# A change to a kernel

A Trainium2 kernel in raw Bass. Each change is traced through the code before it is run; then its result is given, and at the end why.

## The inputs

From the reference program:

~~~python
D_MODEL = 1024
BATCH = 1
SEQ = 256
DEPTH = 1
HA_HEADS = 8
HA_DK = 128
HA_DV = 128
CHUNK = 64
LRU_WIDTH = 1024
LRU_HEADS = 4
LRU_BLOCK = LRU_WIDTH // LRU_HEADS
CONV_WIDTH = 4
RG_C = 8.0
N_EXPERTS = 32
TOP_K = 4
D_FF = 1024
SWIGLU_LIMIT = 7.0
SWIGLU_ALPHA = 1.702
EPS = 1e-5
_IN_SIZES = (HA_HEADS * HA_DK, HA_HEADS * HA_DK, HA_HEADS * HA_DV, HA_HEADS * HA_DV,
             LRU_WIDTH, LRU_WIDTH, D_MODEL, D_MODEL)
IN_COLS = sum(_IN_SIZES)
kernel_name = "hgrn2_rglru_gated_merge_moe_block"
_drawn_inputs = setup_inputs
def setup_inputs(seed: int = 0) -> dict:
    key = jax.random.key(seed)
    ks = jax.random.split(key, 24)
    f32 = jnp.float32
    HK = HA_HEADS * HA_DK
    HV = HA_HEADS * HA_DV
    def nrm(k, shape, scale):
        return jax.random.normal(k, shape, f32) * scale
    a0 = jax.random.uniform(ks[11], (DEPTH, LRU_WIDTH), f32, 0.9, 0.999)
    s0 = a0 ** (1.0 / RG_C)
    lru_lambda = jnp.log(s0) - jnp.log1p(-s0)
    return {
        "x": nrm(ks[0], (BATCH, SEQ, D_MODEL), 1.0),
        "norm_mix": 1.0 + nrm(ks[1], (DEPTH, D_MODEL), 0.02),
        "w_in": nrm(ks[2], (DEPTH, D_MODEL, IN_COLS), D_MODEL ** -0.5),
        "lb_raw": nrm(ks[3], (DEPTH + 1, HK), 0.1),
        "gn_w": 1.0 + nrm(ks[4], (DEPTH, HV), 0.02),
        "conv_w": nrm(ks[5], (DEPTH, CONV_WIDTH, LRU_WIDTH), CONV_WIDTH ** -0.5),
        "conv_b": nrm(ks[6], (DEPTH, LRU_WIDTH), 0.01),
        "w_rg_a": nrm(ks[7], (DEPTH, LRU_HEADS, LRU_BLOCK, LRU_BLOCK), LRU_BLOCK ** -0.5),
        "b_rg_a": nrm(ks[8], (DEPTH, LRU_WIDTH), 0.01),
        "w_rg_x": nrm(ks[9], (DEPTH, LRU_HEADS, LRU_BLOCK, LRU_BLOCK), LRU_BLOCK ** -0.5),
        "b_rg_x": nrm(ks[10], (DEPTH, LRU_WIDTH), 0.01),
        "lru_lambda": lru_lambda,
        "w_proj_a": nrm(ks[12], (DEPTH, HV, D_MODEL), HV ** -0.5),
        "w_proj_b": nrm(ks[13], (DEPTH, LRU_WIDTH, D_MODEL), LRU_WIDTH ** -0.5),
        "w_out": nrm(ks[14], (DEPTH, D_MODEL, D_MODEL), D_MODEL ** -0.5),
        "norm_ffn": 1.0 + nrm(ks[15], (DEPTH, D_MODEL), 0.02),
        "w_router": nrm(ks[16], (DEPTH, D_MODEL, N_EXPERTS), D_MODEL ** -0.5),
        "b_router": nrm(ks[17], (DEPTH, N_EXPERTS), 0.01),
        "w_gu": nrm(ks[18], (DEPTH, N_EXPERTS, D_MODEL, 2 * D_FF), D_MODEL ** -0.5),
        "b_gu": nrm(ks[19], (DEPTH, N_EXPERTS, 2 * D_FF), 0.01),
        "w_down": nrm(ks[20], (DEPTH, N_EXPERTS, D_FF, D_MODEL), D_FF ** -0.5),
        "b_down": nrm(ks[21], (DEPTH, N_EXPERTS, D_MODEL), 0.01),
        "norm_final": 1.0 + nrm(ks[22], (D_MODEL,), 0.02),
    }
def setup_inputs(seed=0):
    import zlib
    import numpy as np
    out = dict(_drawn_inputs(seed))
    spreads = {}
    factors = {'lb_raw': 4.677,
     'gn_w': 2.864,
     'b_rg_a': 26.421,
     'b_rg_x': 22.068,
     'b_gu': 8.0,
     'b_down': 8.0,
     'norm_final': 7.979}
    for name, (base, spread) in spreads.items():
        noise = np.random.default_rng([zlib.crc32(name.encode()), seed]).standard_normal(out[name].shape)
        drawn = base * np.exp(spread * noise) if base else spread * noise
        out[name] = __import__('jax').numpy.asarray(drawn.astype(out[name].dtype))
    for name, factor in factors.items():
        out[name] = (out[name] * factor).astype(out[name].dtype)
    return out
~~~

## The kernel

This version passes the check below. Parts that the changes do not touch are left out, as marked.

~~~python
from contextlib import ExitStack
import numpy as np
import concourse.bass as bass
from concourse import mybir
P = 128
D = 1024
T = 256
TA = T // P
KC = D // P
HEADS = 8
CH = 64
NCH = T // CH
LH = 4
LB = 2
NE = 32
TOPK = 4
SLOTS = 64
PASSES = T // SLOTS
LIMIT = 7.0
ALPHA = 1.702
EPS = 1e-5
# ... lines 22 to 27 stand in the diff
LRU_TILES = 3 * LH
# ... lines 29 to 35 stand in the diff
ORDER = [("qf", h) if i == 0 else ("vg", h) for h in range(HEADS) for i in range(2)]
ORDER += [("xb", 0), ("gate", 0)]
for _n in range(LH):
    ORDER += [("xb", _n + 1)] * (_n + 1 < LH) + [("rg", _n)] + [("gate", _n + 1)] * (_n + 1 < LH)
for _n in range(KC):
    ORDER += [("mgate", _n), ("mproj", _n)]
# ... lines 42 to 49 stand in the diff
    ACT = mybir.ActivationFunctionType
# ... lines 51 to 58 stand in the diff
        cst = sb("cst", [P, K_END])
        causal_m = sb("causal_m", [P, P], i32)
# ... lines 61 to 69 left out
        x_t = sb("x_t", [P, TA, D])
        xn = sb("xn", [P, TA, D])
# ... lines 72 to 78 stand in the diff
        tile_done = sem("tile_done")
# ... lines 80 to 95 stand in the diff
        sigq_ready, sigf_ready, sigg_ready = sem("sigq_ready"), sem("sigf_ready"), sem("sigg_ready")
        qs_ready = sem("qs_ready")
# ... lines 98 to 113 left out
        oA_ready = sem("oA_ready")
# ... lines 115 to 125 left out
        oB_ready = sem("oB_ready")
# ... lines 127 to 159 left out
        hg = sb("hg", [P, len(names), T])
        for i, n in enumerate(names):
            scr[n] = hg[:, i, :]
        msig = [hg[:, 2 * i:2 * i + 2, :].rearrange("p a t -> p (a t)") for i in range(2)]
        q_in, k_in, k_dec = sb("q_in", [P, T]), sb("k_in", [P, T]), sb("k_dec", [P, T])
        gs = [sb(f"gs{i}", [P, T]) for i in range(2)]
        o_sb = [sb(f"o_sb{i}", [P, T]) for i in range(2)]
# ... lines 167 to 170 left out
        S_sb = sb("S_sb", [P, NCH - 1, P])
        dv = sb("dv", [P, 96])
# ... lines 173 to 179 stand in the diff
        bgu = oB[0:NE, :, :].rearrange("p k t -> p (k t)")
        oh = sb("oh", [NE, SLOTS])
# ... lines 182 to 187 left out
        gate = sb("gate", [P, TA, NE])
# ... lines 189 to 195 left out
        junk = hg[:, 4:8, :].rearrange("p a t -> p (a t)")
        xs = LR[4][:, :, :].rearrange("p b n -> p (b n)").rearrange("p (k s) -> p k s", k=KC)
        glu = LR[0][:, :, :].rearrange("p b n -> p (b n)")
        lin = LR[1][:, :, :].rearrange("p b n -> p (b n)")
        sg = LR[5][:, :, :].rearrange("p b n -> p (b n)")
# ... lines 201 to 207 stand in the diff
            return dv[:, c:c + 1]
        block = ctx.enter_context(nc.Block())
        @block.sync
        def _(sp):
            for a in range(TA):
                sp.dma_start(x_t[:, a, :], x[:, a, :]).then_inc(x_in[a], 16)
# ... lines 214 to 230 stand in the diff
            with sp.If(n > SLOTS):
                with sp.Fori(1, PASSES) as p:
                    with sp.Fori(0, NE) as e:
                        load_expert(p * NE + e, e)
            for a in range(TA):
                sp.wait_ge(fin_ready, a + 1)
                sp.dma_start(out[a * P:(a + 1) * P, :], xn[:, a, :]).then_inc(out_done, 16)
            sp.wait_ge(out_done, 16 * TA)
# ... lines 239 to 254 stand in the diff
            def transposes(a, bank0):
                for kb in range(2):
                    for k4 in range(4):
                        k = 4 * kb + k4
                        last = nc.tensor.transpose(PSB[bank0 + kb][:, k4 * P:(k4 + 1) * P], xn[:, a, k * P:(k + 1) * P],
                                                   ident)
                    last.then_inc(xT_done, 1)
            pe.wait_ge(small_in, 32)
            for a in range(TA):
# ... lines 264 to 285 stand in the diff
                        pe.wait_ge(state_ready, p)
                    for a in range(TA):
# ... lines 288 to 290 left out
                        last = nc.tensor.transpose(PSB[5][:, a * P:(a + 1) * P], k_dec[:, a * P:(a + 1) * P], ident)
                    last.then_inc(st1_done, 1)
# ... lines 293 to 301 stand in the diff
                    for n in range(NCH - 1):
                        a, r = n // 2, CH * (n % 2)
                        bank, col = (4, a * P) if n % 2 == 0 else (5, 0)
                        last = nc.tensor.matmul(PSB[bank][:, col:col + P], kdT[r:r + CH, a, :],
                                                v_sb[p % 2][r:r + CH, a, :], start=True, stop=True)
                    last.then_inc(st2_done, 1)
                if h < HEADS:
                    arrived(2 * h + 1)
                    if h >= 1:
# ... lines 311 to 323 stand in the diff
                        pe.wait_ge(osq_ready, p)
# ... lines 325 to 332 left out
                    last.then_inc(o_done, 1)
# ... lines 334 to 342 stand in the diff
                        pe.wait_ge(r_ready, p)
# ... lines 344 to 351 stand in the diff
                    if n == 0:
                        pe.wait_ge(state_ready, HEADS)
                        pe.wait_ge(o_copied, HEADS)
                    else:
                        pe.wait_ge(xb_copied, n)
                    two_blocks(nbk, TILE["xb", n + 1])
                t = TILE["rg", n]
                arrived(t)
                pe.wait_ge(xc_ready, n + 1)
                if n == 0:
                    pe.wait_ge(gs_ready, HEADS)
                    pe.wait_ge(v_ready, HEADS)
                elif n == 1:
                    pe.wait_ge(r_ready, HEADS)
                    pe.wait_ge(osq_ready, HEADS)
                else:
                    pe.wait_ge(rsig_ready, n - 1)
                for g in range(2):
                    for j in range(LB):
                        for i in range(LB):
                            o = g * 512 + i * T + j * P
                            last = nc.tensor.matmul(PSB[bk + 2 + g][:, j * T:(j + 1) * T], ring[:, slot_of(t), o:o + P],
                                                    xc[n % 2][:, i, :], start=(i == 0), stop=(i == LB - 1))
                last.then_inc(tile_done, 1)
                if n + 1 < LH:
                    if n >= 1:
                        pe.wait_ge(oB_ready, n)
                    two_blocks(nbk + 1, TILE["gate", n + 1])
            pe.wait_ge(oA_ready, HEADS)
            pe.wait_ge(oB_ready, LH - 1)
            for m in range(KC):
                t = TILE["mgate", m]
                bk = 2 * (m % 2)
                if m >= 2:
# ... lines 386 to 395 stand in the diff
                    k = 2 * i + k2
                    for n2 in range(2):
                        o = k2 * D + n2 * 512
                        last = nc.tensor.matmul(PSB[2 * a + n2][:, :], merged[:, k, a * P:(a + 1) * P],
                                                ring[:, slot_of(t), o:o + 512], start=(k == 0), stop=(k == KC - 1))
                return last
            def logits(a):
                pe.wait_ge(hT_ready, 2 * (TA + a + 1))
                for k in range(KC):
                    last = nc.tensor.matmul(PSB[6 + a][:, 0:NE], hT[:, k, a * P:(a + 1) * P], wr[:, k, :],
                                            start=(k == 0), stop=(k == KC - 1))
                last.then_inc(lg_done, 1)
            pe.wait_ge(m_ready, KC)
            for i in range(OUT_TILES):
# ... lines 410 to 416 stand in the diff
            transposes(0, 4)
            project_out(1, 2).then_inc(tile_done, 1)
            logits(0)
            project_out(1, 3).then_inc(tile_done, 1)
            pe.wait_ge(xn_ready, TA + 2)
# ... lines 422 to 429 left out
            def gather(it):
                pe.wait_ge(sel_ready, it + 1)
# ... lines 432 to 436 left out
            def scatter(last_one=False):
                for a in range(TA):
                    for n2 in range(2):
                        r = n2 * SLOTS
                        last = nc.tensor.matmul(PSB[2 * a + n2][:, :], gT[r:r + SLOTS, a * P:(a + 1) * P],
                                                ysb[r:r + SLOTS, :], start=False, stop=False, skip_group_check=True)
# ... lines 443 to 445 left out
            def expert(it):
                first = it * E_TILES + (MIX_TILES + 1)
                pe.wait_ge(xs_ready, it + 1)
                pe.wait_ge(oh_ready, it + 1)
                pe.wait_ge(actT_ready, it + 1)
                for g in range(2):
                    for h in range(2):
# ... lines 453 to 459 stand in the diff
                            last = nc.tensor.matmul(PSB[4 + g][h * SLOTS:(h + 1) * SLOTS, :], xs[:, k, :],
                                                    ring[:, k, o:o + 512], start=False, stop=(k == KC - 1))
                    last.then_inc(tile_done, 1)
                pe.wait_ge(y_ready, it + 1)
                pe.wait_ge(gT_ready, it + 1)
                scatter().then_inc(scat_done, 1)
                pe.wait_ge(gsel_ready, it + 2)
# ... lines 467 to 469 left out
                gather(it + 1)
                pe.wait_ge(gT_ready, it + 2)
                pe.wait_ge(act_ready, it + 2)
                for c in range(KC // 2):
                    last = nc.tensor.transpose(PSB[4][:, c * P:(c + 1) * P], ac[:, c * P:(c + 1) * P], ident)
# ... lines 475 to 481 stand in the diff
                            o = k2 * D + n2 * 512
                            last = nc.tensor.matmul(PSB[6][n2 * SLOTS:(n2 + 1) * SLOTS, :],
                                                    acT[:, k % 4, k // 4, :], ring[:, KC + i, o:o + 512],
                                                    start=(k == 0), stop=(k == KC - 1))
                    last.then_inc(tile_done, 1)
            pe.wait_ge(gsel_ready, 1)
            for a in range(TA):
# ... lines 489 to 494 stand in the diff
            n = pe.value_load(cnt[0:1, 0:1], min_val=0, max_val=T)
            with pe.If(n > SLOTS):
                with pe.Fori(1, PASSES) as p:
                    with pe.Fori(0, NE) as e:
# ... lines 499 to 505 left out
        def _(act):
            step = [0]
            def link(ins):
                step[0] += 1
                ins.then_inc(act_step, 1)
                act.wait_ge(act_step, step[0])
            def ln_exp_tables():
                nc.scalar.preload_act_table_set("natural_log_exp_and_others")
            def rstd(src, c, junk):
# ... lines 515 to 525 stand in the diff
            S = scr
            for h in range(HEADS + 2):
                p, pp = h - 1, h - 2
                if 0 <= p < HEADS:
                    act.wait_ge(tile_done, 2 * p + 2)
# ... lines 531 to 545 stand in the diff
                    if h >= 1:
                        act.wait_ge(bcum_ready, h)
                    nc.scalar.activation(S["lnf"][:, :], S["f"][:, :], ACT.Ln).then_inc(lnf_ready, 1)
                if pp >= 0:
                    act.wait_ge(ms_done, pp + 1)
                    if pp >= 1:
                        act.wait_ge(oA_ready, pp)
                    link(nc.scalar.activation(S["rinv"][:, :], PSB[6][:, 0:T], ACT.Ln, bias=eps_t[:, :]))
                    nc.scalar.activation(S["rinv"][:, :], S["rinv"][:, :], ACT.Exp, scale=-0.5).then_inc(r_ready, 1)
                if h < HEADS:
# ... lines 556 to 561 left out
                    act.wait_ge(first_done, 2 * h + 2)
                    if h >= 2:
# ... lines 564 to 569 stand in the diff
                        act.wait_ge(ms_done, p)
                    act.wait_ge(o_copied, p + 1)
                    nc.scalar.activation(S["osq"][:, :], PSB[7][:, 0:T], ACT.Square).then_inc(osq_ready, 1)
            XSQ, ARG, SIG, RS, IG, AD, TH, W = LR
            def copy_branch(n):
                act.wait_ge(tile_done, TILE["xb", n] + 1)
                if n >= 1:
                    act.wait_ge(xc_ready, n)
                nc.scalar.activation(xpad[:, :, CONV - 1:], PSB[4 * (n % 2)][:, :].rearrange("p (b n) -> p b n", b=LB),
                                     ACT.Copy).then_inc(xb_copied, 1)
            copy_branch(0)
            for n in range(LH):
                bk = 4 * (n % 2)
                act.wait_ge(tile_done, TILE["gate", n] + 1)
                if n >= 1:
# ... lines 585 to 592 stand in the diff
                        last = nc.scalar.activation(dst[:, j, :], PSB[bk + 2 + g][:, j * T:(j + 1) * T], ACT.Sigmoid,
                                                    bias=v1(bc + LB * n + j))
                last.then_inc(rsig_ready, 1)
                act.wait_ge(rsig_ready, n + 1)
                for j in range(LB):
                    last = nc.scalar.activation(TH[:, j, :], RS[:, j, :], ACT.Tanh, scale=d1(NC8 + LB * n + j))
                last.then_inc(tanh_ready, 1)
                act.wait_ge(garg_ready, n + 1)
                nc.scalar.activation(SIG[:, :, :], ARG[:, :, :], ACT.Sigmoid, scale=1.5957691216057308).then_inc(gsig_ready, 1)
                ln_exp_tables()
                for j in range(LB):
                    last = nc.scalar.activation(AD[:, j, :], RS[:, j, :], ACT.Exp, scale=d1(C8 + LB * n + j))
# ... lines 605 to 610 left out
            for m in range(KC):
                act.wait_ge(tile_done, TILE["mgate", m] + 1)
# ... lines 613 to 618 stand in the diff
                rstd(xn[:, a, :], 2 + a, junk).then_inc(ssq_ready, 1)
# ... lines 620 to 623 left out
            nc.scalar.activation(gT[:, :], PSB[6][:, 0:T], ACT.Copy).then_inc(gT_ready, 1)
            def expert(it):
                act.wait_ge(glu_ready, it + 1)
                act.wait_ge(act_ready, it + 1)
                nc.scalar.activation(sg[:, :], glu[:, :], ACT.Sigmoid, scale=ALPHA).then_inc(sig_ready, 1)
                act.wait_ge(gT_done, it + 2)
                nc.scalar.activation(gT[:, :], PSB[6][:, 0:T], ACT.Copy).then_inc(gT_ready, 1)
                act.wait_ge(tile_done, it * E_TILES + (MIX_TILES + E_TILES))
                nc.scalar.activation(ysb[:, :], PSB[6][:, :], ACT.Copy).then_inc(y_ready, 1)
# ... lines 633 to 641 left out
            for a in range(TA):
                act.wait_ge(x2_ready, 2 * a + 2)
                rstd(x_t[:, a, :], 4 + a, xn[:, a, :]).then_inc(frs_ready, 1)
        @block.vector
        def _(dve):
            V = nc.vector
            chain = {"sem": dve_step, "n": 0}
            def link(ins):
                chain["n"] += 1
                ins.then_inc(chain["sem"], 1)
                dve.wait_ge(chain["sem"], chain["n"])
# ... lines 653 to 663 left out
            V.tensor_tensor(c8(LBV), vec[:, C_LB0:C_LB0 + 8], vec[:, C_LB1:C_LB1 + 8], ALU.subtract).then_inc(vec_ready, 1)
# ... lines 665 to 680 stand in the diff
            link(V.tensor_scalar(c8(OML), c8(LBV), -1.0, 1.0, ALU.mult, ALU.add))
# ... lines 682 to 690 left out
            link(V.tensor_scalar(c8(T0), c8(T0), 0.0, None, ALU.max))
# ... lines 692 to 697 stand in the diff
                p, pp = h - 1, h - 2
                if 0 <= p < HEADS:
                    dve.wait_ge(sigg_ready, p + 1)
                    if p >= 2:
                        dve.wait_ge(oA_ready, p - 1)
                    V.tensor_tensor(gs[p % 2][:, :], PSB[3][:, 0:T], S["sigg"][:, :], ALU.mult).then_inc(gs_ready, 1)
                if h < HEADS:
# ... lines 705 to 708 left out
                if 0 <= p < HEADS:
# ... lines 710 to 722 left out
                if 0 <= p < HEADS:
# ... lines 724 to 728 left out
                if h < HEADS:
# ... lines 730 to 734 left out
                    V.tensor_tensor(S["dlast"][:, :].rearrange("p (n c) -> p n c", c=CH),
                                    b3[:, :, CH - 1:CH].to_broadcast([P, NCH, CH]), b3, ALU.subtract).then_inc(bcum_ready, 1)
# ... lines 737 to 744 stand in the diff
                    dve.wait_ge(o_done, p + 1)
                    if p >= 2:
                        dve.wait_ge(oA_ready, p - 1)
                    V.tensor_copy(o_sb[p % 2][:, :], PSB[7][:, 0:T]).then_inc(o_copied, 1)
                if h < HEADS:
# ... lines 750 to 753 left out
            XSQ, ARG, SIG, RS, IG, AD, TH, W = LR
            def convolve(n):
                x_c = xc[n % 2]
                dve.wait_ge(xb_copied, n + 1)
                if n >= 2:
                    dve.wait_ge(tile_done, TILE["rg", n - 2] + 1)
# ... lines 760 to 772 left out
            for n in range(LH):
                bk = 4 * (n % 2)
# ... lines 775 to 777 left out
                V.tensor_tensor(ARG[:, :, :], gate_ps, XSQ[:, :, :], ALU.mult).then_inc(garg_ready, 1)
                if n + 1 < LH:
# ... lines 780 to 783 left out
                link(V.tensor_tensor(SIG[:, :, :], gate_ps, SIG[:, :, :], ALU.mult))
# ... lines 785 to 787 left out
                V.tensor_tensor(W[:, :, :], TH[:, :, :], W[:, :, :], ALU.subtract).then_inc(w_ready, 1)
# ... lines 789 to 791 left out
                dve.wait_ge(decay_ready, n + 1)
# ... lines 793 to 799 stand in the diff
                s2 = msig[m % 2]
                link(V.tensor_tensor(s2, PSB[1 + 2 * (m % 2)][:, :], s2, ALU.mult))
                V.tensor_tensor(merged[:, m, :], s2[:, 0:T], s2[:, T:2 * T], ALU.add).then_inc(m_ready, 1)
# ... lines 803 to 813 stand in the diff
                link(V.tensor_tensor(lg[:, a, :], PSB[6 + a][:, 0:NE], br[:, :], ALU.add))
# ... lines 815 to 818 left out
                link(V.tensor_tensor(oneh[:, :, :], iota_k, topf[:, a, 0:TOPK].unsqueeze(2).to_broadcast([P, TOPK, NE]),
# ... lines 820 to 823 left out
                link(V.tensor_tensor(oneh[:, :, :], oneh[:, :, :], e4[:, a, 0:TOPK].unsqueeze(2).to_broadcast([P, TOPK, NE]),
                                     ALU.mult))
                link(V.tensor_reduce(gate[:, a, :], oneh[:, :, :].rearrange("p k e -> p e k"), AX.X, ALU.add))
                link(V.tensor_scalar(gates[:, a, 0:NE], gate[:, a, :], e4[:, a, 5:6], None, ALU.mult))
                V.tensor_copy(gsel[:, a, :].rearrange("p (h e) -> p h e", h=2)[:, :, 0:NE],
                              gates[:, a, 0:NE].unsqueeze(1).to_broadcast([P, 2, NE])).then_inc(gated, 1)
# ... lines 830 to 836 stand in the diff
            dve.wait_ge(rank_done, 1)
# ... lines 838 to 843 left out
            nffn_b = vec[:, C_NFFN:C_NFFN + KC].unsqueeze(2).to_broadcast([P, KC, SLOTS])
            def select(it):
                for a in range(TA):
                    last = V.tensor_scalar(sel[:, a, :], iota_m[:, 0:SLOTS], ranks[:, a, bass.ds(it, 1)], None, ALU.is_equal)
                last.then_inc(sel_ready, 1)
            def take_gathered():
                V.tensor_tensor(xs[:, :, :], PSB[7][:, :].rearrange("p (k s) -> p k s", k=KC), nffn_b,
                                ALU.mult).then_inc(xs_ready, 1)
            def expert(it, e):
                chain = [it * STEPS]
                def link(ins):
                    chain[0] = chain[0] + 1
                    ins.then_inc(moe_step, 1)
                    dve.wait_ge(moe_step, chain[0])
                dve.wait_ge(gT_ready, it + 1)
# ... lines 859 to 862 left out
                dve.wait_ge(xs_ready, it + 1)
                select(it + 1)
                dve.wait_ge(tile_done, it * E_TILES + (MIX_TILES + KC))
                V.tensor_scalar(glu, PSB[4][:, :], LIMIT, None, ALU.min).then_inc(glu_ready, 1)
                link(V.tensor_scalar(lin, PSB[5][:, :], LIMIT, -LIMIT, ALU.min, ALU.max))
                dve.wait_ge(glu_ready, it + 1)
                link(V.scalar_tensor_tensor(lin, lin, 1.0, glu, ALU.add, ALU.mult))
                dve.wait_ge(sig_ready, it + 1)
# ... lines 871 to 873 left out
                dve.wait_ge(actT_done, it + 1)
                V.tensor_copy(acT[:, :, :, :].rearrange("p c h s -> p (c h s)"), PSB[4][:, :]).then_inc(actT_ready, 1)
                dve.wait_ge(gath_done, it + 2)
                take_gathered()
            select(0)
# ... lines 879 to 884 stand in the diff
                V.tensor_copy(gates[:, :, q * NE:(q + 1) * NE], gates[:, :, 0:NE])
# ... lines 886 to 889 left out
            with dve.Fori(0, NE) as e:
# ... lines 891 to 893 left out
            with dve.If(n > SLOTS):
                with dve.Fori(1, PASSES) as p:
                    with dve.Fori(0, NE) as e:
                        expert(p * NE + e, e)
            for a in range(TA):
                dve.wait_ge(moe_done, a + 1)
                for n2 in range(2):
                    c = slice(n2 * 512, (n2 + 1) * 512)
                    V.tensor_tensor(x_t[:, a, c], PSB[2 * a + n2][:, :], x_t[:, a, c], ALU.add).then_inc(x2_ready, 1)
# ... lines 903 to 918 left out
def kernel(**inputs):
# ... lines 920 to 929 left out
    q, f, v, g, xb, gb, ga, gbb = (8 * n for n in range(8))
# ... lines 931 to 935 left out
        if kind in ("xb", "gate"):
# ... lines 937 to 950 left out
    b_gu = i["b_gu"][0].reshape(NE, D, 2).transpose(0, 2, 1).reshape(NE, 2 * D)
    b_down = np.zeros((2, SLOTS, 512), np.float32)
    b_down[:, :NE] = i["b_down"][0].reshape(NE, 2, 512).transpose(1, 0, 2)
    b_down = b_down.reshape(P, 512)
    consts, causal = constants()
    arrays = {
# ... lines 957 to 959 left out
        "b_router": np.tile(i["b_router"], (P, 1)),
        "w_gu": w_gu, "b_gu": b_gu, "w_down": i["w_down"][0], "b_down": b_down,
        "norm_final": np.tile(i["norm_final"][None], (P, 1)),
# ... lines 963 to 970 left out
~~~

## The check

Each version is built for the chip and then run in the instruction-level simulator with its race detector on. The run must end, and the outputs must be finite and agree with the reference within bounds. A version can fail by a data race, a semaphore race, a deadlock, NaN or inf, wrong values, a read of memory that it has not written, or a refusal by the build. The simulator fills memory that was never written with NaN and refuses most reads of bytes that still belong to an earlier tile.

## Change 1, to the kernel above

~~~diff
--- before.py
+++ after.py
@@ -22,6 +22,7 @@
 CONV = 4
 RG_C = 8.0
 RING = 12
+MIX_RING = 8
 TILE_F = 2048
 E_TILES = 12
 HG_TILES = 2 * HEADS
@@ -29,7 +30,7 @@
 MERGE_TILES = 2 * KC
 OUT_TILES = 4
 MIX_TILES = HG_TILES + LRU_TILES + MERGE_TILES + OUT_TILES
-assert MIX_TILES % RING == 0 and E_TILES == RING
+assert MIX_TILES % MIX_RING == 0 and E_TILES == RING
 C_NMIX, C_NFFN, C_GN, C_CW, C_CB, C_BA, C_BX, C_LAM, C_LB0, C_LB1 = (8 * i for i in (0, 1, 2, 3, 7, 8, 9, 10, 11, 12))
 N_VEC = 104
 K_ID, K_MEAN, K_RESET, K_IOTA, K_TRI, K_ONE, K_WRAP, K_END = 0, 128, 256, 512, 640, 768, 896, 896 + NE + 1
@@ -42,8 +43,13 @@
 ORDER += [("out", _n) for _n in range(OUT_TILES)]
 assert len(ORDER) == MIX_TILES
 TILE = {name: t for t, name in enumerate(ORDER)}
+SPLIT = [(t, b) for t, (kind, _) in enumerate(ORDER) for b in range(2)
+         if kind in ("qf", "xb", "gate", "mgate", "mproj") or (kind, b) == ("vg", 1)]
+SPLIT_OF = {tb: m for m, tb in enumerate(SPLIT)}
+SPLIT_BUFS = 4
 def build(nc, x, vecs, consts, causal, mixw, w_router, b_router, w_gu, b_gu, w_down, b_down, norm_final, out):
     f32 = mybir.dt.float32
+    f32r = mybir.dt.float32r
     i32 = mybir.dt.int32
     u32 = mybir.dt.uint32
     ALU = mybir.AluOpType
@@ -51,8 +57,13 @@
     AX = mybir.AxisListType
     ctx = ExitStack()
     with ctx:
+        start = {}
         def sb(name, shape, dt=f32):
-            return ctx.enter_context(nc.sbuf_tensor(name, shape, dt))
+            buf = ctx.enter_context(nc.sbuf_tensor(name, shape, dt))
+            start[name] = nc.sbuf_base - 4 * int(np.prod(shape[1:]))
+            return buf
+        def over(name, shape, under, offset=0):
+            return nc.alloc_sbuf_tensor_at(name, shape, f32r, offset=start[under] + offset)
         def sem(name):
             return ctx.enter_context(nc.semaphore(name))
         ring = sb("ring", [P, RING, TILE_F])
@@ -72,7 +83,14 @@
         hT = sb("hT", [P, KC, T])
         oA = sb("oA", [P, KC, T])
         oB = sb("oB", [P, KC, T])
-        merged = sb("merged", [P, KC, T])
+        hT_s = (over("hT_hi", [P, KC, T], "hT"), sb("hT_lo", [P, KC, T], f32r))
+        oA_s = (over("oA_hi", [P, KC, T], "oA"), over("oA_lo", [P, KC, T], "xn"))
+        oB_s = (over("oB_hi", [P, KC, T], "oB"), over("oB_lo", [P, KC, T], "x_t"))
+        hT_f = x_t[:, :, :].rearrange("p a (k t) -> p (a k) t", t=T)
+        w_s = [over(f"w_{part}", [P, SPLIT_BUFS, D], "ring", 4 * (MIX_RING * TILE_F + i * SPLIT_BUFS * D))
+               for i, part in enumerate(("hi", "lo"))]
+        def split_buf(part, m):
+            return w_s[part][:, m % SPLIT_BUFS, :]
         ss = sb("ss", [P, 8])
         PSB = [ctx.enter_context(nc.psum_tensor(f"psb{i}", [P, 512], f32)) for i in range(8)]
         full = [sem(f"ring_full{i}") for i in range(RING)]
@@ -80,16 +98,21 @@
         x_in = [sem(f"x_in{a}") for a in range(TA)]
         small_in = sem("small_in")
         causal_in = sem("causal_in")
-        late_in = sem("late_in")
+        router_in = sem("router_in")
+        x_again = sem("x_again")
+        moe_in = sem("moe_in")
+        hi_ready = sem("hi_ready")
+        lo_ready = sem("lo_ready")
         out_done = sem("out_done")
         def slot_of(t):
-            return t % RING
+            return t % MIX_RING
         act_step = sem("act_step")
         dve_step = sem("dve_step")
         ssq_ready = sem("ssq_ready")
         xn_ready = sem("xn_ready")
         xT_done = sem("xT_done")
         hT_ready = sem("hT_ready")
+        hT_hi_ready, hT_lo_ready = sem("hT_hi_ready"), sem("hT_lo_ready")
         vec_ready = sem("vec_ready")
         lam_y = sem("lam_y")
         first_done = sem("first_done")
@@ -173,7 +196,9 @@
         LBV, OML, C8, NC8, Y8, T0, T1, T2, T3, T4 = (8 * i for i in range(10))
         xpad = sb("xpad", [P, LB, T + CONV - 1])
         xc = [sb(f"xc{i}", [P, LB, T]) for i in range(2)]
-        LR = [sb(f"lr{i}", [P, LB, T]) for i in range(8)]
+        lr = sb("lr", [P, 8, LB, T])
+        LR = [lr[:, i, :, :] for i in range(8)]
+        merged = lr[:, 0:4, :, :].rearrange("p i b t -> p (i b) t")
         wr = sb("wr", [P, KC, NE])
         br = sb("br", [P, NE])
         nfin = oA[:, 4:8, :].rearrange("p k t -> p (k t)")
@@ -201,7 +226,7 @@
         acT = LR[6][:, :, :].rearrange("p b n -> p (b n)").rearrange("p (c h s) -> p c h s", c=KC // 2, h=2)
         ac = LR[2][:, :, :].rearrange("p b n -> p (b n)")
         gT = sb("gT", [P, T])
-        ysb = LR[3][:, :, :].rearrange("p b n -> p (b n)")
+        ysb = hg[:, 8:10, :].rearrange("p a t -> p (a t)")
         def v1(c):
             return vec[:, c:c + 1]
         def d1(c):
@@ -214,17 +239,28 @@
             sp.dma_start(cst[:, :], consts).then_inc(small_in, 16)
             sp.dma_start(vec[:, :], vecs).then_inc(small_in, 16)
             for t in range(MIX_TILES):
-                if t >= RING:
-                    sp.wait_ge(tile_done, t - RING + 1)
+                if t >= MIX_RING:
+                    sp.wait_ge(tile_done, t - MIX_RING + 1)
                 sp.dma_start(ring[:, slot_of(t), :], mixw[t]).then_inc(full[slot_of(t)], 16)
             def load_expert(it, e):
                 for i in range(E_TILES):
-                    sp.wait_ge(tile_done, it * E_TILES + (MIX_TILES - RING + i + 1))
+                    if it is not FIRST:
+                        sp.wait_ge(tile_done, it * E_TILES + (MIX_TILES - E_TILES + i + 1))
+                    elif i < MIX_RING:
+                        sp.wait_ge(tile_done, MIX_TILES - MIX_RING + i + 1)
                     src = (w_gu[e, i] if i < KC else
                            w_down[e, 2 * P * (i - KC):2 * P * (i - KC + 1), :].rearrange("(b p) n -> p b n", p=P))
                     dst = ring[:, i, :] if i < KC else ring[:, i, :].rearrange("p (b n) -> p b n", b=2)
                     sp.dma_start(dst, src).then_inc(full[i], 16)
-            with sp.Fori(0, NE) as e:
+            sp.wait_ge(tile_done, MIX_TILES - OUT_TILES)
+            for a in range(TA):
+                sp.dma_start(x_t[:, a, :], x[:, a, :]).then_inc(x_again, 16)
+            sp.dma_start(ysb, b_down).then_inc(moe_in, 16)
+            sp.dma_start(nfin, norm_final).then_inc(moe_in, 16)
+            sp.dma_start(bgu, b_gu).then_inc(moe_in, 16)
+            FIRST = "first"
+            load_expert(FIRST, 0)
+            with sp.Fori(1, NE) as e:
                 load_expert(e, e)
             sp.wait_ge(route_ready, 1)
             n = sp.value_load(cnt[0:1, 0:1], min_val=0, max_val=T)
@@ -239,16 +275,16 @@
         @block.gpsimd
         def _(pool):
             pool.dma_start(causal_m[:, :], causal).then_inc(causal_in, 16)
-            pool.dma_start(wr[:, :, :], w_router).then_inc(late_in, 16)
-            pool.dma_start(br[:, :], b_router).then_inc(late_in, 16)
-            pool.wait_ge(tile_done, MIX_TILES - OUT_TILES)
-            pool.dma_start(ysb, b_down).then_inc(late_in, 16)
-            pool.dma_start(nfin, norm_final).then_inc(late_in, 16)
-            pool.dma_start(bgu, b_gu).then_inc(late_in, 16)
+            pool.dma_start(wr[:, :, :], w_router).then_inc(router_in, 16)
+            pool.dma_start(br[:, :], b_router).then_inc(router_in, 16)
+            for m, (t, b) in enumerate(SPLIT):
+                pool.wait_ge(hi_ready, m + 1)
+                nc.gpsimd.tensor_tensor(split_buf(1, m), ring[:, slot_of(t), b * D:(b + 1) * D],
+                                        split_buf(0, m).bitcast(f32), ALU.subtract).then_inc(lo_ready, 1)
         @block.tensor
         def _(pe):
             def arrived(t):
-                pe.wait_ge(full[slot_of(t)], 16 * (t // RING + 1))
+                pe.wait_ge(full[slot_of(t)], 16 * (t // MIX_RING + 1))
             def wblk(t, b, k):
                 o = b * D + k * P
                 return ring[:, slot_of(t), o:o + P]
@@ -264,22 +300,26 @@
                 pe.wait_ge(xn_ready, a + 1)
                 transposes(a, 4 + 2 * a)
             def proj_T(bank, col, t, b, rhs):
+                m = SPLIT_OF[t, b]
+                pe.wait_ge(lo_ready, m + 1)
                 for k in range(KC):
-                    last = nc.tensor.matmul(PSB[bank][:, col:col + T], wblk(t, b, k), rhs[:, k, :],
-                                            start=(k == 0), stop=(k == KC - 1))
+                    for i, (wp, xp) in enumerate(((0, 0), (0, 1), (1, 0))):
+                        last = nc.tensor.matmul(PSB[bank][:, col:col + T], split_buf(wp, m)[:, k * P:(k + 1) * P],
+                                                rhs[xp][:, k, :], start=(k == 0 and i == 0),
+                                                stop=(k == KC - 1 and i == 2))
                 return last
-            pe.wait_ge(hT_ready, 4)
+            pe.wait_ge(hT_lo_ready, 4)
             for h in range(HEADS + 1):
                 p = h - 1
                 if h < HEADS:
                     arrived(2 * h)
                     if h >= 1:
                         pe.wait_ge(qs_ready, h)
-                    proj_T(0, 0, 2 * h, 0, hT).then_inc(first_done, 1)
+                    proj_T(0, 0, 2 * h, 0, hT_s).then_inc(first_done, 1)
                 else:
                     arrived(TILE["xb", 0])
                     pe.wait_ge(qs_ready, HEADS)
-                    proj_T(0, 0, TILE["xb", 0], 0, hT)
+                    proj_T(0, 0, TILE["xb", 0], 0, hT_s)
                 if p >= 0:
                     pe.wait_ge(kq_ready, p + 1)
                     if p >= 1:
@@ -293,9 +333,9 @@
                 if h < HEADS:
                     if h >= 1:
                         pe.wait_ge(sigf_ready, h)
-                    proj_T(1, 0, 2 * h, 1, hT).then_inc(tile_done, 1)
+                    proj_T(1, 0, 2 * h, 1, hT_s).then_inc(tile_done, 1)
                 else:
-                    proj_T(0, T, TILE["xb", 0], 1, hT).then_inc(tile_done, 1)
+                    proj_T(0, T, TILE["xb", 0], 1, hT_s).then_inc(tile_done, 1)
                 if p >= 0:
                     pe.wait_ge(sc_ready, p + 1)
                     pe.wait_ge(v_ready, p + 1)
@@ -311,13 +351,13 @@
                         pe.wait_ge(v_ready, h)
                     for a in range(TA):
                         for k in range(KC):
-                            last = nc.tensor.matmul(PSB[2][:, a * P:(a + 1) * P], hT[:, k, a * P:(a + 1) * P],
+                            last = nc.tensor.matmul(PSB[2][:, a * P:(a + 1) * P], hT_f[:, k, a * P:(a + 1) * P],
                                                     wblk(2 * h + 1, 0, k), start=(k == 0), stop=(k == KC - 1))
                     last.then_inc(first_done, 1)
                 else:
                     arrived(TILE["gate", 0])
                     pe.wait_ge(sigf_ready, HEADS)
-                    proj_T(1, 0, TILE["gate", 0], 0, hT)
+                    proj_T(1, 0, TILE["gate", 0], 0, hT_s)
                 if p >= 0:
                     pe.wait_ge(state_ready, p + 1)
                     if p >= 1:
@@ -334,9 +374,9 @@
                 if h < HEADS:
                     if h >= 1:
                         pe.wait_ge(gs_ready, h)
-                    proj_T(3, 0, 2 * h + 1, 1, hT).then_inc(tile_done, 1)
+                    proj_T(3, 0, 2 * h + 1, 1, hT_s).then_inc(tile_done, 1)
                 else:
-                    proj_T(1, T, TILE["gate", 0], 1, hT).then_inc(tile_done, 1)
+                    proj_T(1, T, TILE["gate", 0], 1, hT_s).then_inc(tile_done, 1)
                 if p >= 0:
                     pe.wait_ge(osq_ready, p + 1)
                     if p >= 1:
@@ -344,8 +384,8 @@
                     nc.tensor.matmul(PSB[6][:, 0:T], mean_m, scr["osq"][:, :], start=True, stop=True).then_inc(ms_done, 1)
             def two_blocks(bank, t):
                 arrived(t)
-                proj_T(bank, 0, t, 0, hT)
-                proj_T(bank, T, t, 1, hT).then_inc(tile_done, 1)
+                proj_T(bank, 0, t, 0, hT_s)
+                proj_T(bank, T, t, 1, hT_s).then_inc(tile_done, 1)
             for n in range(LH):
                 bk, nbk = 4 * (n % 2), 4 * ((n + 1) % 2)
                 if n + 1 < LH:
@@ -386,10 +426,10 @@
                     pe.wait_ge(m_ready, m - 1)
                 two_blocks(bk, t)
                 arrived(t + 1)
-                proj_T(bk + 1, 0, t + 1, 0, oA)
+                proj_T(bk + 1, 0, t + 1, 0, oA_s)
                 if m == 0:
                     pe.wait_ge(oB_ready, LH)
-                proj_T(bk + 1, T, t + 1, 1, oB).then_inc(tile_done, 1)
+                proj_T(bk + 1, T, t + 1, 1, oB_s).then_inc(tile_done, 1)
             def project_out(a, i):
                 t = TILE["out", i]
                 for k2 in range(2):
@@ -410,7 +450,7 @@
                 arrived(TILE["out", i])
                 last = project_out(0, i)
             last.then_inc(yo_done, 1)
-            pe.wait_ge(late_in, 80)
+            pe.wait_ge(router_in, 32)
             project_out(1, 0).then_inc(tile_done, 1)
             project_out(1, 1).then_inc(tile_done, 1)
             pe.wait_ge(xn_ready, TA + 1)
@@ -453,7 +493,7 @@
                         nc.tensor.matmul(PSB[4 + g][h * SLOTS:(h + 1) * SLOTS, :], oh[:, :],
                                          bgu[:, g * D + h * 512:g * D + (h + 1) * 512], start=True, stop=False)
                 for k in range(KC):
-                    pe.wait_ge(full[k], it * 16 + 16 * (MIX_TILES // RING + 1))
+                    pe.wait_ge(full[k], it * 16 + 16 * (MIX_TILES // MIX_RING + 1))
                     for g in range(2):
                         for h in range(2):
                             o = g * D + h * 512
@@ -475,7 +515,7 @@
                 last.then_inc(actT_done, 1)
                 pe.wait_ge(actT_ready, it + 2)
                 for i in range(E_TILES - KC):
-                    pe.wait_ge(full[KC + i], it * 16 + 16 * (MIX_TILES // RING + 1))
+                    pe.wait_ge(full[KC + i], it * 16 + 16)
                     for k2 in range(2):
                         k = 2 * i + k2
                         for n2 in range(2):
@@ -489,6 +529,7 @@
                 last = nc.tensor.transpose(PSB[6][:, a * P:(a + 1) * P], gsel[:, a, :], ident)
             last.then_inc(gT_done, 1)
             gather(0)
+            pe.wait_ge(moe_in, 48)
             with pe.Fori(0, NE) as e:
                 expert(e)
             pe.wait_ge(route_ready, 1)
@@ -515,11 +556,30 @@
                 link(nc.scalar.activation(junk, src, ACT.Square, accum_out=ss[:, c:c + 1]))
                 link(nc.scalar.activation(ss[:, c:c + 1], ss[:, c:c + 1], ACT.Ln, scale=1.0 / D, bias=eps_t[:, :]))
                 return nc.scalar.activation(ss[:, c:c + 1], ss[:, c:c + 1], ACT.Exp, scale=-0.5)
+            def split(m):
+                if m >= SPLIT_BUFS:
+                    t, b = SPLIT[m - SPLIT_BUFS]
+                    if ORDER[t][0] == "qf" and b == 0:
+                        act.wait_ge(first_done, t + 1)
+                    else:
+                        act.wait_ge(tile_done, t + 1)
+                t, b = SPLIT[m]
+                act.wait_ge(full[slot_of(t)], 16 * (t // MIX_RING + 1))
+                nc.scalar.activation(split_buf(0, m), ring[:, slot_of(t), b * D:(b + 1) * D], ACT.Copy).then_inc(hi_ready, 1)
+            def split_tile(kind, n):
+                for b in range(2):
+                    split(SPLIT_OF[TILE[kind, n], b])
             ln_exp_tables()
             act.wait_ge(vec_ready, 1)
             for a in range(TA):
                 act.wait_ge(x_in[a], 16)
                 rstd(x_t[:, a, :], a, xn[:, a, :]).then_inc(ssq_ready, 1)
+            for i in range(SPLIT_BUFS):
+                split(i)
+                a, kb = i // 2, i % 2
+                piece = (slice(None), slice(4 * kb, 4 * kb + 4), slice(a * P, (a + 1) * P))
+                act.wait_ge(hT_ready, i + 1)
+                nc.scalar.activation(hT_s[0][piece], hT_f[piece], ACT.Copy).then_inc(hT_hi_ready, 1)
             act.wait_ge(vec_ready, 2)
             nc.scalar.activation(dv[:, Y8:Y8 + 8], dv[:, Y8:Y8 + 8], ACT.Exp, scale=-1.0).then_inc(lam_y, 1)
             nc.scalar.activation(dv[:, LBV:LBV + 8], dv[:, LBV:LBV + 8], ACT.Exp, scale=-1.0).then_inc(lam_y, 1)
@@ -531,15 +591,18 @@
                     if p >= 1:
                         act.wait_ge(gs_ready, p)
                     nc.scalar.activation(S["sigg"][:, :], PSB[3][:, 0:T], ACT.Sigmoid).then_inc(sigg_ready, 1)
+                    split(SPLIT_OF[2 * p + 1, 1] + SPLIT_BUFS)
                 if h < HEADS:
                     act.wait_ge(first_done, 2 * h + 1)
                     if h >= 1:
                         act.wait_ge(qs_ready, h)
                     nc.scalar.activation(S["sigq"][:, :], PSB[0][:, 0:T], ACT.Sigmoid).then_inc(sigq_ready, 1)
+                    split(SPLIT_OF[2 * h, 0] + SPLIT_BUFS)
                     act.wait_ge(tile_done, 2 * h + 1)
                     if h >= 1:
                         act.wait_ge(f_ready, h)
                     nc.scalar.activation(S["sigf"][:, :], PSB[1][:, 0:T], ACT.Sigmoid).then_inc(sigf_ready, 1)
+                    split(SPLIT_OF[2 * h, 1] + SPLIT_BUFS)
                 ln_exp_tables()
                 if h < HEADS:
                     act.wait_ge(f_ready, h + 1)
@@ -564,6 +627,8 @@
                         act.wait_ge(o_done, h - 1)
                     nc.scalar.activation(v_sb[h % 2][:, :, :], PSB[2][:, 0:T].rearrange("p (a n) -> p a n", a=TA),
                                          ACT.Copy).then_inc(v_ready, 1)
+                if h == HEADS:
+                    split_tile("xb", 1)
                 if 0 <= p < HEADS:
                     act.wait_ge(o_done, p + 1)
                     if p >= 1:
@@ -585,8 +650,10 @@
                     act.wait_ge(oB_ready, n)
                 nc.scalar.activation(XSQ[:, :, :], PSB[bk + 1][:, :].rearrange("p (b n) -> p b n", b=LB),
                                      ACT.Square).then_inc(gsq_ready, 1)
+                split_tile(*(("gate", n + 1) if n + 1 < LH else ("mproj", 0)))
                 if n + 1 < LH:
                     copy_branch(n + 1)
+                    split_tile(*(("xb", n + 2) if n + 2 < LH else ("mgate", 0)))
                 act.wait_ge(tile_done, TILE["rg", n] + 1)
                 for g, (dst, bc) in enumerate(((RS, C_BA), (IG, C_BX))):
                     for j in range(LB):
@@ -613,6 +680,9 @@
                 if m >= 2:
                     act.wait_ge(m_ready, m - 1)
                 nc.scalar.activation(msig[m % 2], PSB[2 * (m % 2)][:, :], ACT.Sigmoid).then_inc(msig_ready, 1)
+                if m + 1 < KC:
+                    split_tile("mgate", m + 1)
+                    split_tile("mproj", m + 1)
             ln_exp_tables()
             for a in range(TA):
                 act.wait_ge(x1_ready, 2 * a + 2)
@@ -665,16 +735,22 @@
             def normed(src, c, a):
                 dve.wait_ge(ssq_ready, c + a + 1)
                 V.tensor_scalar(xn[:, a, :], src[:, a, :], ss[:, c + a:c + a + 1], None, ALU.mult).then_inc(xn_ready, 1)
-            def fill_hT(a, bank0, c_norm, count):
+            def fill_hT(dst, a, bank0, c_norm, count):
                 for kb in range(2):
                     dve.wait_ge(xT_done, count + kb + 1)
                     w = vec[:, c_norm + 4 * kb:c_norm + 4 * kb + 4].unsqueeze(2).to_broadcast([P, 4, P])
-                    V.tensor_tensor(hT[:, 4 * kb:4 * kb + 4, a * P:(a + 1) * P],
+                    V.tensor_tensor(dst[:, 4 * kb:4 * kb + 4, a * P:(a + 1) * P],
                                     PSB[bank0 + kb][:, :].rearrange("p (k t) -> p k t", k=4), w, ALU.mult).then_inc(hT_ready, 1)
             for a in range(TA):
                 normed(x_t, 0, a)
-            for a in range(TA):
-                fill_hT(a, 4 + 2 * a, C_NMIX, 2 * a)
+            dve.wait_ge(xn_ready, TA)
+            for a in range(TA):
+                fill_hT(hT_f, a, 4 + 2 * a, C_NMIX, 2 * a)
+            for i in range(4):
+                a, kb = i // 2, i % 2
+                piece = (slice(None), slice(4 * kb, 4 * kb + 4), slice(a * P, (a + 1) * P))
+                dve.wait_ge(hT_hi_ready, i + 1)
+                V.tensor_tensor(hT_s[1][piece], hT_f[piece], hT_s[0][piece].bitcast(f32), ALU.subtract).then_inc(hT_lo_ready, 1)
             dve.wait_ge(lam_y, 2)
             link(V.tensor_scalar(c8(LBV), c8(LBV), 1.0, None, ALU.add))
             link(V.reciprocal(c8(LBV), c8(LBV)))
@@ -692,6 +768,9 @@
             link(V.scalar_tensor_tensor(c8(T3), c8(T3), 2.0, c8(T0), ALU.mult, ALU.add))
             link(V.tensor_scalar(c8(NC8), c8(T3), RG_C, None, ALU.mult))
             V.tensor_scalar(c8(C8), c8(T3), -RG_C, None, ALU.mult).then_inc(vec_ready, 1)
+            def split_out(dst, ks, src):
+                link(V.tensor_copy(dst[0][:, ks, :], src))
+                return V.tensor_tensor(dst[1][:, ks, :], src, dst[0][:, ks, :].bitcast(f32), ALU.subtract)
             dve.wait_ge(causal_in, 16)
             S = scr
             for h in range(HEADS + 2):
@@ -737,8 +816,9 @@
                 if pp >= 0:
                     dve.wait_ge(r_ready, pp + 1)
                     link(V.tensor_tensor(o_sb[pp % 2][:, :], o_sb[pp % 2][:, :], S["rinv"][:, :], ALU.mult))
-                    V.scalar_tensor_tensor(oA[:, pp, :], o_sb[pp % 2][:, :], v1(C_GN + pp), gs[pp % 2][:, :],
-                                           ALU.mult, ALU.mult).then_inc(oA_ready, 1)
+                    link(V.scalar_tensor_tensor(o_sb[pp % 2][:, :], o_sb[pp % 2][:, :], v1(C_GN + pp), gs[pp % 2][:, :],
+                                                ALU.mult, ALU.mult))
+                    split_out(oA_s, slice(pp, pp + 1), o_sb[pp % 2][:, :].unsqueeze(1)).then_inc(oA_ready, 1)
                 if h < HEADS:
                     dve.wait_ge(exps_ready, h + 1)
                 if 0 <= p < HEADS:
@@ -793,7 +873,8 @@
                 for j in range(LB):
                     last = V.tensor_tensor_scan(ARG[:, j, :], AD[:, j, :], IG[:, j, :], 0.0, ALU.mult, ALU.add)
                 link(last)
-                V.tensor_tensor(oB[:, LB * n:LB * (n + 1), :], ARG[:, :, :], SIG[:, :, :], ALU.mult).then_inc(oB_ready, 1)
+                link(V.tensor_tensor(ARG[:, :, :], ARG[:, :, :], SIG[:, :, :], ALU.mult))
+                split_out(oB_s, slice(LB * n, LB * (n + 1)), ARG[:, :, :]).then_inc(oB_ready, 1)
             for m in range(KC):
                 dve.wait_ge(msig_ready, m + 1)
                 dve.wait_ge(tile_done, TILE["mproj", m] + 1)
@@ -803,11 +884,12 @@
             V.memset(gsel[:, :, :], 0.0)
             def residual(a):
                 dve.wait_ge(*((yo_done, 1) if a == 0 else (tile_done, MIX_TILES)))
+                dve.wait_ge(x_again, 32)
                 for n2 in range(2):
                     c = slice(n2 * 512, (n2 + 1) * 512)
                     V.tensor_tensor(xn[:, a, c], PSB[2 * a + n2][:, :], x_t[:, a, c], ALU.add).then_inc(x1_ready, 1)
                 dve.wait_ge(x1_ready, 2 * a + 2)
-            dve.wait_ge(late_in, 80)
+            dve.wait_ge(router_in, 32)
             iota_k = iota_m[:, 0:NE].unsqueeze(1).to_broadcast([P, TOPK, NE])
             def choose(a):
                 dve.wait_ge(lg_done, a + 1)
@@ -830,7 +912,7 @@
             for a in range(TA):
                 residual(a)
                 normed(xn, 2, a)
-                fill_hT(a, 4, C_NFFN, 4 + 2 * a)
+                fill_hT(hT, a, 4, C_NFFN, 4 + 2 * a)
                 choose(a)
             dve.wait_ge(gated, 2)
             V.tensor_copy(cmax[:, :], e4[:, 0, 5:6]).then_inc(gsel_ready, 1)
@@ -879,6 +961,7 @@
             V.tensor_copy(oh[:, :], ident[0:NE, 0:1].to_broadcast([NE, SLOTS])).then_inc(oh_ready, 1)
             V.tensor_copy(e4[:, 0, 7:8], cmax[:, :]).then_inc(actT_ready, 1)
             V.tensor_copy(e4[:, 1, 7:8], cmax[:, :]).then_inc(act_ready, 1)
+            dve.wait_ge(moe_in, 48)
             V.tensor_copy(e4[:, 1, 6:7], cmax[:, :]).then_inc(y_ready, 1)
             for q in range(1, PASSES):
                 V.tensor_scalar(ranks[:, :, q * NE:(q + 1) * NE], rank2, float(-SLOTS * q), None, ALU.add)
~~~

### Trace

1. The hunks in order.
- Constants: `MIX_RING = 8`, the assert, `SPLIT`, `SPLIT_OF`, `SPLIT_BUFS = 4`, `f32r`.
- Allocation: `start`, `over`; `merged` moves into `lr`; `hT_hi`, `oA_hi`, `oB_hi` lie on `hT`, `oA`, `oB`; `oA_lo` on `xn`; `oB_lo` and `hT_f` on `x_t`; `hT_lo` is new; `w_hi`, `w_lo` lie on ring slots 8 to 11; `ysb` moves to `hg[:, 8:10]`.
- Semaphores: `late_in` becomes `router_in`, `moe_in`, `x_again`; `hi_ready`, `lo_ready`, `hT_hi_ready`, `hT_lo_ready` are added.
- SP: ring period 8, a special first expert, and x, b_down, norm_final and b_gu loads.
- GpSimd: the `lo` subtractions.
- PE: three products per block, `hT_f` for v, new `full` counts, new waits.
- ACT: `split` and the hT copies.
- DVE: `fill_hT` gets a destination, hT_lo, `split_out`, `x_again`, `moe_in`.

2. Sizes. Slot 8 starts at 8 × 2048 × 4 = 65536 bytes. `w_hi` takes 4 × 1024 × 4 = 16384, `w_lo` the next 16384, which ends at 98304 = 12 slots. The old `merged` was 8 KiB, `hT_lo` is 8 KiB, and `lr` equals the eight old tiles, so space does not grow. `start[name]` subtracts the row size from the base after allocation. Every base taken belongs to a buffer whose row is a multiple of 8 KiB, so end rounding cannot shift it. The allocator's own code is not printed.

3. Mix ring counts. There are 16 + 12 + 16 + 4 = 48 tiles, six per slot. For t = 8 SP waits `tile_done` 1; for t = 47 it waits 40. The readers of t wait for `16 * (t // MIX_RING + 1)`: 16 at t = 0, 96 at t = 47. ACT and GpSimd now read the slot too. Could SP overwrite under them? PE reaches the block only after `pe.wait_ge(lo_ready, m + 1)`, GpSimd after `hi_ready`, so `tile_done` for t implies that both reads completed.

4. Order of splits. `SPLIT` holds 3 per head (qf b0, qf b1, vg b1): 0..23. Then xb0 24-25, gate0 26-27, xb1 28-29, gate1 30-31, xb2 32-33, gate2 34-35, xb3 36-37, gate3 38-39, mgate0 40-41, mproj0 42-43, and on to 71. GpSimd counts `hi_ready` by m, so ACT has to issue in that order. The prologue gives 0..3. At h = 0: 3·0+4 = 4, then 5. At h = 1: p = 0 gives 6, then 7, 8. At h = 7: 24, 25, 26. At h = 8: 27, then `split_tile("xb", 1)` gives 28, 29. In the LRU loop n = 0 gives gate1 30-31 and xb2 32-33; n = 1 gives 34-37; n = 2 gives gate3 38-39 and mgate0 40-41; n = 3 gives mproj0 42-43. The merge adds 44..71. The order is unbroken.

5. Reuse of split buffers. Split m waits for the reader of m-4. For m = 4 that is (0, b0): `first_done` 1, met by the first projection of head 0. For m = 7 it is block 3, (2, b0): `first_done` 3. Head h increments `first_done` twice, so `t + 1` = 2h + 1 fits. All others wait `tile_done` t + 1. GpSimd writes lo only after the hi of the same m, hence after the same release.

6. Could these waits lock? Head h on PE needs 3h, issued by ACT in iteration h-1 after `tile_done` 2h-2, and 3h+1, 3h+2, also in iteration h-1. At h = 8 PE needs 27, which ACT issues after `tile_done` 16. Splits 28-29 wait for `tile_done` 17. PE gives it after xb0 b1, behind `kq_ready` 8. ACT has already issued the exponentials of head 7 and `rinv` of pp = 6, while its `osq` for p = 7 is needed only later on PE. DVE's `r_ready` 7 is met before the split. In the LRU, gate n+1 waits for gate n, just awaited; xb n+2 waits for xb n+1, which `copy_branch` awaited. In the merge, mproj m+1 waits for mproj m, which PE runs from splits already issued. No cycle appears in the printed lines.

7. Start-up. DVE writes `hT_f` over `x_t` once `dve.wait_ge(xn_ready, TA)` shows that both norms have read it; ACT's reads lie behind `ssq_ready`. `hT_f` has 2 × 4 rows of 256, the right [P, 8, 256]. ACT waits `hT_ready` i + 1 and DVE waits `hT_hi_ready` i + 1; the DVE fills all precede those waits. `vec_ready` 2 and `lam_y` follow without crossing. PE waits `hT_lo_ready` 4, which covers the hi, lo and fp32 copies.

8. `oA_lo` on `xn`: first written at h = 2, while the transposes that read `xn` ended before `xT_done` 4, which DVE awaited. `split_out` links its copy before the subtraction, so the same-engine read hazard of the Trainium skill's VectorE page is fenced. The in-place `o_sb` product is linked too, and `o_sb` is rewritten only after `oA_ready`. `oB_lo` on `x_t`: last fp32 reader is the v product of head 7, whose PE successors DVE has awaited before LRU n = 0.

9. `merged` on `lr` 0..3 (XSQ, ARG, SIG, RS). Is any still being read? DVE writes m = 0 after `tile_done` of mproj 0, which stands behind `oB_ready` 4; ACT's last read of RS is behind `decay_ready`. `glu` and `lin` reuse 0 and 1 only after `tile_done` 56. The omitted views of lines 182 to 195 cannot be judged.

10. The tail. `sp.wait_ge(tile_done, MIX_TILES - OUT_TILES)` is 44, reached after the last read of `oA_s`, `oB_s`, `hT_s`, `w_s`. So the loads to `x_t`, `nfin` and `bgu` are free, and residual waits `x_again` 32, both DMAs. `ysb` in `hg` 8:10 clears `msig` (0:4) and `junk` (4:8); the length of `names` is not printed. PE waits `moe_in` 48, and DVE also waits it before `y_ready` 1 and the final norm.

11. First expert. Slots 0..7 wait 41..48; slots 8..11 follow in SP order after 48, past the last split read. `full[k]` for k < 8 stands at 96 and the expert waits 112; `full[8..11]` starts at 0 and waits 16. Expert 1 waits 49 + i, the release of expert 0's slot i. `FIRST` is bound before the call and never enters arithmetic.

12. Legality and values. GpSimd takes SBUF only, as the skill's GPSIMD page demands, three operands of [P, 1024]. Both matmul operands are f32r, the output fp32, 256 columns in one bank, and start is set only for k = 0, i = 0. The halves of a bank are successive groups, so the bits cleared by the second start harm no open group. hi·hi + hi·lo + lo·hi drops only lo·lo. Every hi and lo byte is written through an f32r view before PE reads it. How closely f32r rounds, the Trainium skill does not say.

13. Weighing. No fault was met. The riskiest new access is the SP load of `x_t` and slots 8 to 11 over live split data, closed by the wait for `tile_done` 44 and then 48. What remains is the unseen builder rules for f32r and the unprinted aliases. The forecast is a pass.

Verdict before the run: it passes the check (chance of passing: 83 in 100).

### Result

The version passed the check.

## Why change 1 passed

A near version failed with a data race:

~~~text
RaceCondition: Single-core race (core 0)
WRITE(x_t) without proper synchronization with prior op READ(x_t) which is DVE instruction #11, but this WRITE is only synchronized with DVE instructions through #10.
Prior Instruction I-3900 : DVE TensorScalarPtr wait:S[ssq_ready]>=2 out=[dt.float32@xn_set+1024:[[2048, 128], [1, 1024]]] in=[dt.float32@x_t_set+1024:[[2048, 128], [1, 1024]], dt.float32@ss_set+1:[[8, 128], [1, 1]]] op0=AluOpType.mult reverse0=False op1=AluOpType.bypass reverse1=False apply_transpose=False is_tensor_scalar_addr=False is_scalar_tensor_tensor=False is_tensor_tensor_scan=False negate_second_output=False  update:S[xn_ready]++1
[cut]
~~~

From that version to this one:

~~~diff
--- before.py
+++ after.py
@@ -744,4 +744,5 @@
             for a in range(TA):
                 normed(x_t, 0, a)
+            dve.wait_ge(xn_ready, TA)
             for a in range(TA):
                 fill_hT(hT_f, a, 4 + 2 * a, C_NMIX, 2 * a)
~~~

The near version broke at start-up on DVE. `hT_f` is a view of `x_t`, so `fill_hT(hT_f, ...)` now overwrites the tensor that `normed(x_t, 0, a)` reads.

`hT_f` rows 0..3 lie in `x_t[:, 0, :]` and rows 4..7 in `x_t[:, 1, :]`. The second fill (a = 0, kb = 1) therefore writes into the second half of `x_t`, after waiting only for `xT_done` 2. That count comes from `transposes(0, 4)`, which stands behind `xn_ready` 1. It shows that the first norm finished and says nothing about the second.

The near version's message names that gap. The prior read is the DVE op at `x_t_set+1024` that waits `ssq_ready` 2 and increments `xn_ready`, that is, `normed(x_t, 0, 1)`, DVE instruction #11. The write was synchronized only through #10, likely the norm of a = 0. The message does not print the writing instruction; the fill with kb = 1 is likely.

The line that differs, `dve.wait_ge(xn_ready, TA)`, waits for both norms. The rule comes from the message: the checker does not accept DVE program order between a read and a later overwrite, and wants a wait or an explicit drain. ACT's reads of `x_t` are covered by `ssq_ready`, which both norms await.

The trace in hindsight. The forecast was right. Step 7 decided it: it quotes `dve.wait_ge(xn_ready, TA)` as the line that protects both norms' reads, which the near version's message confirms for the second norm. It does not work out that `xT_done` 2 leaves the second norm uncovered. Step 13 ranks the SP loads as riskiest, but step 7 had already closed the real place. Steps 2, 9 and 10 rested partly on left-out lines or the unprinted allocator, and step 12 left f32r rounding open. The pass settles, for the simulator, the build, the aliases and the accuracy on these inputs; the chip is not run.

To carry over. When a change lays a buffer's output over the input of earlier instructions on the same engine, as `hT_f` over `x_t` here, map which half each write hits, and check that a wait or an explicit drain covers every earlier read, not only the one the data chain happens to imply.
